# A change to a kernel

A Trainium2 kernel in Tile. Each change is traced through the code before it is run; then its result is given, and at the end why.

## The inputs

From the reference program:

~~~python
D_MODEL = 1024
BATCH = 1
SEQ = 1024
DEPTH = 1
A_HEADS = 8
A_HEAD_DIM = 64
A_WIDTH = A_HEADS * A_HEAD_DIM
IDX_HEADS = 8
IDX_DIM = 32
INDEX_TOPK = 256
SPARSE_Q_BLOCK = 64
N_BUCKETS = 32
MAX_DISTANCE = 128
B_HEADS = 4
B_KEY_DIM = 64
B_VAL_DIM = 128
B_KEY_WIDTH = B_HEADS * B_KEY_DIM
B_WIDTH = B_HEADS * B_VAL_DIM
GATE_RANK = 16
GATE_TEMP = 16.0
GLA_CHUNK = 64
MIX_WIDTH = A_WIDTH + B_WIDTH
PROJ_SPLITS = (A_WIDTH, A_WIDTH, A_WIDTH,
               IDX_HEADS * IDX_DIM, IDX_DIM, IDX_HEADS,
               B_KEY_WIDTH, B_KEY_WIDTH, B_WIDTH,
               GATE_RANK, B_WIDTH)
PROJ_WIDTH = 3 * A_WIDTH + IDX_HEADS * IDX_DIM + IDX_DIM + IDX_HEADS + 2 * B_KEY_WIDTH + B_WIDTH + GATE_RANK + B_WIDTH
N_GROUPS = 4
EXPERTS_PER_GROUP = 8
N_EXPERTS = N_GROUPS * EXPERTS_PER_GROUP
EXPERT_TOPK = 2
D_EXPERT = 256
EPS = 1e-6
kernel_name = "hymba_dsa_gla_hier_moe_layer"
_drawn_inputs = setup_inputs
def setup_inputs(seed: int = 0) -> dict:
    key = jax.random.key(seed)
    ks = jax.random.split(key, 20)
    f32 = jnp.float32
    nrm = lambda k, shape, scale: jax.random.normal(k, shape, f32) * scale
    return {
        "x": nrm(ks[0], (BATCH, SEQ, D_MODEL), 1.0),
        "norm1_g": 1.0 + nrm(ks[1], (DEPTH, D_MODEL), 0.01),
        "w_in": nrm(ks[2], (DEPTH, D_MODEL, PROJ_WIDTH), D_MODEL ** -0.5),
        "q_norm_g": 1.0 + nrm(ks[3], (DEPTH, A_HEAD_DIM), 0.01),
        "k_norm_g": 1.0 + nrm(ks[4], (DEPTH, A_HEAD_DIM), 0.01),
        "rel_bias": nrm(ks[5], (N_BUCKETS, A_HEADS), 0.5),
        "gla_gate_w2": nrm(ks[6], (DEPTH, GATE_RANK, B_KEY_WIDTH), GATE_RANK ** -0.5),
        "gla_gate_b": nrm(ks[7], (DEPTH, B_KEY_WIDTH), 0.1),
        "gla_out_norm_g": 1.0 + nrm(ks[8], (DEPTH, B_VAL_DIM), 0.01),
        "w_out": nrm(ks[9], (DEPTH, MIX_WIDTH, D_MODEL), MIX_WIDTH ** -0.5),
        "norm2_g": 1.0 + nrm(ks[10], (DEPTH, D_MODEL), 0.01),
        "w_router_group": nrm(ks[11], (DEPTH, D_MODEL, N_GROUPS), D_MODEL ** -0.5),
        "b_router_group": nrm(ks[12], (DEPTH, N_GROUPS), 0.01),
        "w_router_expert": nrm(ks[13], (DEPTH, D_MODEL, N_EXPERTS), D_MODEL ** -0.5),
        "b_router_expert": nrm(ks[14], (DEPTH, N_EXPERTS), 0.01),
        "w_exp_gate": nrm(ks[15], (DEPTH, N_EXPERTS, D_MODEL, D_EXPERT), D_MODEL ** -0.5),
        "w_exp_up": nrm(ks[16], (DEPTH, N_EXPERTS, D_MODEL, D_EXPERT), D_MODEL ** -0.5),
        "w_exp_down": nrm(ks[17], (DEPTH, N_EXPERTS, D_EXPERT, D_MODEL), D_EXPERT ** -0.5),
    }
def setup_inputs(seed=0):
    import zlib
    import numpy as np
    out = dict(_drawn_inputs(seed))
    spreads = {}
    factors = {'norm1_g': 2.768,
     'q_norm_g': 8.0,
     'k_norm_g': 8.0,
     'gla_out_norm_g': 4.208,
     'norm2_g': 3.089,
     'b_router_group': 4.868,
     'b_router_expert': 4.497}
    for name, (base, spread) in spreads.items():
        noise = np.random.default_rng([zlib.crc32(name.encode()), seed]).standard_normal(out[name].shape)
        drawn = base * np.exp(spread * noise) if base else spread * noise
        out[name] = __import__('jax').numpy.asarray(drawn.astype(out[name].dtype))
    for name, factor in factors.items():
        out[name] = (out[name] * factor).astype(out[name].dtype)
    return out
~~~

## The kernel

This version passes the check below. Parts that the changes do not touch are left out, as marked.

~~~python
from contextlib import ExitStack
from itertools import chain
from statistics import NormalDist
import numpy as np
import concourse.bass as bass
import concourse.tile as tile
from concourse import mybir
from concourse._compat import with_exitstack
F32 = mybir.dt.float32
F32R = mybir.dt.float32r
F16 = mybir.dt.float16
BF = mybir.dt.bfloat16
I32 = mybir.dt.int32
U8 = mybir.dt.uint8
AF = mybir.ActivationFunctionType
OP = mybir.AluOpType
AX = mybir.AxisListType
PSUM = bass.MemoryType.PSUM
DRAM = bass.MemoryType.DRAM
P = 128
S = 1024
D = 1024
NT = S // P
KC = D // P
EPS = 1e-6
QA, KA, VA, IQ, GLR, QB, KB, VB, RG = 0, 512, 1024, 1536, 2856, 1832, 2088, 2344, 2872
TOPK = 256
TARGET = 252.0
NSEARCH = 7
NEG = -1e30
MARK = -3e38
OUTSIDE = -2e38
MARK_T = -2.5e38
CAP = 96
NE = 32
WBUFS = 9
XBUFS = 2
MT = 1
H2 = 2
STEPS = (4, 9, 24, 45, 46)
SPLIT0 = "GVGGGGGG"
AHEAD = (1, 5)
SLT = 3
DEEP = 2
RING = (4, 8)
YBUFS = 1
FIRST = 1
LASTK = 4
LASTD = 512
SPLIT1 = "VVVVVVGV"
AFTER = (4, 5, 6, 7)
OPER = 22
OPO = 1
SLOPE = ((), (1.0, 0.0), (1.0, 0.0), (1.0, 0.0))
ROOM = (2.2, 2.8, 3.3, 3.3)
OROOM = (0, 0, 0, 6000, 6000, 6000, 6000, 6000, 0)
H2T = 1
GBUFS = 9
LOG_FLOOR = -21.0 * 16.0
LEVELS = (64, 32, 16, 8)
BUCKET_START = [0, 1, 2, 3, 4, 5, 6, 7, 8, 9, 10, 11, 12, 13, 14, 15, 16, 19, 21, 24, 27, 31, 35, 40, 46, 52, 59,
                67, 77, 87, 99, 113]
CF_ZQ = 0
CF_CS = CF_ZQ + 6
CF_TOK = CF_CS + 6
CF_IOTA8 = CF_TOK + NT
CF_FILL = CF_IOTA8 + 8
CF_STEP = CF_FILL + NT
CF_IDENT = CF_STEP + 4
CF_EPS = CF_IDENT + P
CF_N = CF_EPS + 2
CH_TRI = 0
CH_ONE = P
CH_IOTA = 2 * P
CH_N = CH_IOTA + NE
def constants():
    cf = np.zeros((P, CF_N), np.float32)
    dist = np.maximum(255 - np.arange(384), 0)
    bucket = np.searchsorted(np.array(BUCKET_START), dist, side="right") - 1
    cb = np.zeros((P, 384), np.float32)
    cb[bucket, np.arange(384)] = 1.0
    cb[31] -= 1.0
    nd = NormalDist()
    for j in range(6):
        for p in range(P):
            n = (j + 2) * P + p + 1
            z = nd.inv_cdf(1.0 - TARGET / (n + 0.5))
            cf[p, CF_ZQ + j] = z
            cf[p, CF_CS + j] = 1.0 / (n * nd.pdf(z))
    ar = np.arange(P)
    cf[:, CF_TOK:CF_TOK + NT] = ar[:, None] + P * np.arange(NT)[None]
    cf[:, CF_IOTA8:CF_IOTA8 + 8] = np.arange(8)[None]
    cf[:, CF_FILL:CF_FILL + NT] = CAP - 1 - ar[:, None] - P * np.arange(NT)[None]
    cf[:, CF_STEP:CF_STEP + 4] = 32.0 * np.arange(4)[None]
    cf[:, CF_IDENT:CF_IDENT + P] = np.eye(P)
    cf[:, CF_EPS:CF_EPS + 2] = EPS, 64 * EPS
    ch = np.zeros((P, CH_N), np.float32)
    ch[:, CH_TRI:CH_TRI + P] = ar[:, None] < ar[None]
    ch[:, CH_ONE:CH_ONE + P] = 1.0
    ch[:, CH_IOTA:CH_IOTA + NE] = np.arange(NE)[None]
    cm = np.zeros((P, 5, P), np.float32)
    s, t = ar[:, None], ar[None]
    for i, h in enumerate(LEVELS):
        cm[:, i] = (s // (2 * h) == t // (2 * h)) & (s % (2 * h) < h) & (t % (2 * h) >= h)
    cm[:, 4] = (s // 8 == t // 8) & (s <= t)
    return np.concatenate([cf, ch, cm.reshape(P, 5 * P), cb], axis=1)
@with_exitstack
def layer(ctx, tc, x, norm1_g, w_in, q_norm_g, k_norm_g, rel_bias, gla_gate_w2, gla_gate_b, gla_out_norm_g, w_out,
          norm2_g, w_router_group, b_router_group, w_router_expert, b_router_expert, w_exp_gate, w_exp_up,
          w_exp_down, con, out, dbg={}):
    nc = tc.nc
    V, A, G, T = nc.vector, nc.scalar, nc.gpsimd, nc.tensor
    def dump(name, ap):
        if name in dbg:
            nc.sync.dma_start(dbg[name], ap)
    def f32(ap):
        return ap.bitcast(F32)
    A.preload_act_table_set("natural_log_exp_and_others")
    const = ctx.enter_context(tc.tile_pool(name="const", bufs=1, side="left"))
    p_psum = ExitStack()
    psum = p_psum.enter_context(tc.tile_pool(name="psum", bufs=2, space=PSUM))
    n_mm, n_tp = 3, 2
    dram = ctx.enter_context(tc.tile_pool(name="dram", bufs=1, space=DRAM))
    def ps_pj():
        return psum.tile([P, 512], F32, tag="pj", name="pj", bufs=2)
    def ps_tp():
        return psum.tile([P, 4, P], F32, tag="tp", name="tp", bufs=n_tp)
    def ps_mm():
        return psum.tile([P, 512], F32, tag="mm", name="mm", bufs=n_mm)
    def ps_po():
        return psum.tile([P, 512], F32, tag="po", name="po", bufs=1)
    def rsqrt(pool, y, ss, scale, bias, n, eng=None):
        e = eng or V
        u = pool.tile([P, n], F32, name="rs_u", tag=f"rs_u{n}")
        w = pool.tile([P, n], F32, name="rs_w", tag=f"rs_w{n}")
        A.activation(w, ss, AF.Ln, scale=scale, bias=eps[bias])
        A.activation(w, w, AF.Exp, scale=-0.5)
        e.tensor_scalar(u, ss, -0.5 * scale, -0.5 * bias, op0=OP.mult, op1=OP.add)
        if n == 1 and not eng:
            V.scalar_tensor_tensor(u, w, u, w, op0=OP.mult, op1=OP.mult)
        else:
            e.tensor_tensor(u, u, w, op=OP.mult)
            e.tensor_tensor(u, u, w, op=OP.mult)
        if eng:
            e.tensor_scalar(u, u, 1.5, None, op0=OP.add)
            e.tensor_tensor(y, w, u, op=OP.mult)
        else:
            V.scalar_tensor_tensor(y, u, 1.5, w, op0=OP.add, op1=OP.mult)
    cf = const.tile([P, CF_N], F32, name="cf")
    nc.sync.dma_start(cf, con[:, :CF_N])
    ident = cf[:, CF_IDENT:CF_IDENT + P]
    eps = {EPS: cf[:, CF_EPS:CF_EPS + 1], 64 * EPS: cf[:, CF_EPS + 1:CF_EPS + 2]}
    ch = const.tile([P, CH_N], F16, name="ch")
    g1 = const.tile([P, KC], F32, name="g1")
    gvo = const.tile([P, 1], F32, name="gvo")
    gb = const.tile([P, 2], F32, name="gb")
    rb = const.tile([32, 8], F32, name="rb")
    gqk = const.tile([P, 1], F32, name="gqk")
    gk_ = const.tile([P, 1], F32, name="gk_")
    rstd = const.tile([P, NT], F32, name="rstd")
    nrstd = const.tile([P, NT], F32, name="nrstd")
    ssq = const.tile([P, NT], F32, name="ssq")
    small = const
    h2d = dram.tile([S, D + NE], F32, name="h2d")
    skew = dram.tile([8, P, 384], F32, name="skew")
    mixd = [dram.tile([P, KC, P], F32, name=f"mixd{t}") for t in range(NT)]
    rtp = ctx.enter_context(tc.tile_pool(name="rtp", bufs=1, side="left"))
    sel = rtp.tile([P, NT, NE], F16, name="sel")
    gates_k = rtp.tile([P, NT, NE], F32, name="gates_k")
    p_mask = ExitStack()
    mkp = p_mask.enter_context(tc.tile_pool(name="mkp", bufs=1, side="left"))
    gm = mkp.tile([P, 5, P], U8, name="gm")
    w2 = mkp.tile([16, 256], F32, name="w2")
    glr = mkp.tile([P, NT, 16], F32, name="glr")
    maskb = mkp.tile([P, NT * (NT + 1) // 2 * P], BF, name="maskb")
    def mask(t, a=0, b=None):
        o = t * (t + 1) // 2 * P
        return maskb[:, o + a:o + ((t + 1) * P if b is None else b)]
    p_h = ExitStack()
    hp = p_h.enter_context(tc.tile_pool(name="hp", bufs=NT, side="right"))
    wp = p_h.enter_context(tc.tile_pool(name="wp", bufs=WBUFS, side="right"))
    hT = []
    p2 = ExitStack()
    gqp = p2.enter_context(tc.tile_pool(name="gqp", bufs=10, side="right"))
    p1 = ExitStack()
    scp = p1.enter_context(tc.tile_pool(name="scp", bufs=1, side="left"))
    acc = {t: scp.tile([P, (t + 1) * P], F32, name=f"acc{t}") for t in range(2, NT)}
    p1b = ExitStack()
    idp = p1b.enter_context(tc.tile_pool(name="idp", bufs=2, side="left"))
    p1c = ExitStack()
    w1p = p1c.enter_context(tc.tile_pool(name="w1p", bufs=1, side="right"))
    def load_w(pieces, pool=None, width=384):
        wh, wl = [], []
        for kk in range(0, KC, 2):
            raw = wp.tile([P, 2, 384], F32, tag="wr", name="wr", bufs=3)[:, :, :width]
            o = 0
            for c, n in pieces:
                nc.sync.dma_start(raw[:, :, o:o + n],
                                  w_in[0, kk * P:(kk + 2) * P, c:c + n].rearrange("(k p) c -> p k c", p=P))
                o += n
            for k in range(2):
                a = (pool or wp).tile([P, width], F32R, tag=f"wh{kk + k}" if pool else "wh", name="wh")
                b = (pool or wp).tile([P, width], F32R, tag=f"wl{kk + k}" if pool else "wl", name="wl")
                A.activation(a, raw[:, k], AF.Copy)
                (V if pool else G).tensor_tensor(b, raw[:, k], f32(a), op=OP.subtract)
                wh.append(a)
                wl.append(b)
        return wh, wl
    def project_steps(t, w, done, width=384):
        wh, wl = w
        ps = ps_pj()
        for k in range(KC):
            hh, hl = hT[t][:, 0, k], hT[t][:, 1, k]
            for i, (x_, y_) in enumerate(((hh, wh), (hh, wl), (hl, wh))):
                T.matmul(ps[:, :width], x_, y_[k], start=(k == 0 and i == 0), stop=(k == KC - 1 and i == 2))
                if k == KC - 1 and i == 2:
                    done(ps)
                yield width * 0.43
    def project(t, w, width=384):
        out_ = []
        for _ in project_steps(t, w, out_.append, width):
            pass
        return out_[0]
    def prepare(t):
        xt = idp.tile([P, D], F32, name="xt", tag="big", bufs=3)
        nc.sync.dma_start(xt, x[0, t * P:(t + 1) * P])
        hT.append(hp.tile([P, 2, KC, P], F32R, name="hT", tag="hT"))
        sq = idp.tile([P, D], BF, name="sq", tag="sq", bufs=1)
        for hf in range(2):
            tp = ps_tp()
            for k in range(4):
                T.transpose(tp[:, k], xt[:, (hf * 4 + k) * P:(hf * 4 + k + 1) * P], ident)
            hi, lo = (hT[t][:, i, hf * 4:hf * 4 + 4] for i in range(2))
            xs = idp.tile([P, 4, P], F32, name="xs", tag="xs")
            V.tensor_tensor(xs, tp, g1[:, hf * 4:hf * 4 + 4, None].to_broadcast([P, 4, P]), op=OP.mult)
            A.activation(hi, xs, AF.Copy)
            V.tensor_tensor(lo, xs, f32(hi), op=OP.subtract)
        c = slice(t, t + 1)
# ... lines 239 to 254 left out
    k4T = idp.tile([P, S], F32R, name="k4T", bufs=1)
    iww = idp.tile([P, NT, 8], F32, name="iww", bufs=1)
    q4Ts = {}
    prs = {}
    def index_evac(t, pj):
        pr = prs[t] = idp.tile([P, 312], F32, name="pr", tag="pr")
        A.activation(pr, pj[:, :312], AF.Copy, scale=rstd[:, t:t + 1])
        V.tensor_scalar(iww[:, t], pr[:, 288:296], 0.0625, None, op0=OP.mult)
    def index_operands(t):
        pr = prs[t]
        k4 = idp.tile([P, 2, 2, 32], F32R, name="k4", tag="k4")
# ... lines 266 to 274 left out
        q4 = idp.tile([P, 8, 2, 2, 32], F32R, name="q4", tag="q4", bufs=1)
# ... lines 276 to 280 left out
        q4T = idp.tile([P, 8, P], F32R, name="q4T", tag="q4T", bufs=3)
# ... lines 282 to 288 left out
    def score_steps(t):
        q4T = q4Ts[t]
        L = (t + 1) * P
        for h in range(8):
            rl = idp.tile([P, S], F32, name="rl", tag="big", bufs=3)
# ... lines 294 to 307 left out
    def qkv_load(p):
        c = p * P
        return load_w([(QB + c, P), (KB + c, P), (VB + 2 * c, P)])
    def vr_load(p):
        c = p * P
        return load_w([(VB + 2 * c + P, P), (RG + 2 * c, 2 * P)])
    def evac_qkv(p, t, pj):
        gq[p, t] = gqp.tile([P, 384], F32, name="gq", tag="gq", bufs=GBUFS)
        A.activation(gq[p, t], pj[:, :384], AF.Copy, scale=rstd[:, t:t + 1])
    def evac_vr(p, t, pj):
        g = pools["gvp"].tile([P, 384], F32, name="gv", tag="gv", bufs=GBUFS)
        gv[p, t] = g
        A.activation(g[:, :P], pj[:, :P], AF.Copy, scale=rstd[:, t:t + 1])
        e = g[:, P:]
        A.activation(e, pj[:, P:384], AF.Exp, scale=nrstd[:, t:t + 1])
        A.activation(e, e, AF.Ln, bias=1.0)
        A.activation(e, e, AF.Exp, scale=-1.0)
        V.scalar_tensor_tensor(e, pj[:, P:384], rstd[:, t:t + 1], e, op0=OP.mult, op1=OP.mult)
    def project_qkv(p, t, w):
        evac_qkv(p, t, project(t, w))
    def project_vr(p, t, w):
        evac_vr(p, t, project(t, w))
    for t in range(2, NT):
        prepare(t)
    craw = idp.tile([P, CH_N + 5 * P], F32, name="craw", tag="big", bufs=3)
# ... lines 333 to 335 left out
    def filler():
# ... lines 337 to 343 left out
        pools["gvp"] = p2.enter_context(tc.tile_pool(name="gvp", bufs=1, side="right"))
# ... lines 345 to 360 left out
    with tc.manual_schedule(engines={mybir.EngineType.PE}):
        fill = filler()
        complete = 3
        for t in range(2, NT):
            while complete < t:
                complete = max(complete, next(fill)[1])
            for room in score_steps(t):
                while room > 0:
                    ns, c = next(fill)
                    room -= ns
                    complete = max(complete, c)
        for _ in fill:
            pass
    gvp = pools["gvp"]
    bsk = wp.tile([P, 2, 384], F32, tag="wr", name="bsk", bufs=3)
# ... lines 376 to 383 left out
    glp = p2.enter_context(tc.tile_pool(name="glp", bufs=1, side="right"))
    srp = p1.enter_context(tc.tile_pool(name="srp", bufs=2, side="left"))
    st = {n: srp.tile([P, 6], F32, name="st_" + n, bufs=1) for n in
          "s1 s2 mean sd v c lo hi clo chi num den w tmp".split()}
    gei = srp.tile([P, 6], I32, name="gei", bufs=1)
    lti = srp.tile([P, 6], I32, name="lti", bufs=1)
    for t in range(2, NT):
        j = t - 2
        m = t * P
        jk = srp.tile([P, S], F32, name="jk", tag="jk")
        A.activation(jk[:, :m], acc[t][:, :m], AF.Copy, accum_out=st["s1"][:, j:j + 1])
        jk = srp.tile([P, S], F32, name="jk", tag="jk")
# ... lines 396 to 410 left out
    def search(it):
        for t in range(2, NT):
            j = t - 2
            jk = srp.tile([P, S], F32, name="jk", tag="jk")
# ... lines 415 to 439 left out
    nbad = const.tile([P, 1], F32, name="nbad")
    def search_end():
# ... lines 442 to 448 left out
        zero = srp.tile([P, P], F32, name="zero", tag="zero", bufs=1)
# ... lines 450 to 456 left out
    def make_mask(t):
        j = t - 2
        L = (t + 1) * P
        m8 = srp.tile([P, 8], F32, name="m8", tag="m8")
        k8 = srp.tile([P, 8], F32, name="k8", tag="k8")
        kp = srp.tile([P, 8], I32, name="kp", tag="kp")
        b1 = srp.tile([P, S], F32, name="b1", tag="jk")
# ... lines 464 to 469 left out
        b2 = srp.tile([P, S], F32, name="b2", tag="jk")
        V.match_replace(b2[:, :L], k8, b1[:, :L], MARK)
        V.tensor_scalar(mask(t), b2[:, :L], MARK_T, -NEG, op0=OP.is_gt, op1=OP.mult)
    st_s = [glp.tile([P, P], F32, name=f"st_s{p}") for p in range(2)]
    at = [glp.tile([P, 2, 2, P], F32, name=f"at{i}") for i in range(1)]
    for a in at:
        G.memset(a, 0.0)
    def halves(ap, h):
        v = ap.rearrange("p a t -> p (a t)").rearrange("p (n s) -> p n s", s=2 * h)
        return v[:, :, :h], v[:, :, h:]
    def by_head():
        return [ps_mm()[:, :2 * P].rearrange("p (i t) -> p i t", i=2) for _ in range(2)]
    stage, gla_out = {}, {}
    def run(g):
        for _ in g:
            pass
    def weave(main, fill):
        room = 0
        for ns in main:
            room += ns
            while room > 0:
                ns = next(fill, None)
                if ns is None:
                    room = 0
                    break
                room -= ns
    def gla1(p, u):
        ts = (2 * u, 2 * u + 1)
# ... lines 498 to 501 left out
        qk = glp.tile([P, 4, P], F32, name="qk", tag="qk", bufs=2)
# ... lines 503 to 507 left out
        glT = glp.tile([16, 2, P], F32, name="glT", tag="glT")
# ... lines 509 to 512 left out
        zb = glp.tile([P, 2, P], F32, name="zb", tag="zb")
        l = glp.tile([P, 2, P], F32, name="l", tag="l")
# ... lines 515 to 521 left out
        b = glp.tile([P, 2, P], F32, name="b", tag="b")
        bc = glp.tile([P, 2, P], F32, name="bc", tag="bc")
# ... lines 524 to 526 left out
        dd = glp.tile([P, 6, 2, P], F32, name="dd", tag="dd", bufs=2)
# ... lines 528 to 537 left out
        en = glp.tile([P, 2, P], F32, name="en", tag="en", bufs=2)
        A.activation(en, dd[:, 5], AF.Exp, scale=-0.0625)
        A.activation(dd, dd, AF.Exp, scale=0.0625)
        eb = glp.tile([P, 2, P], F32, name="eb", tag="eb", bufs=2)
        A.activation(eb, b, AF.Exp, scale=0.0625)
        el = glp.tile([P, 2], F32, name="el", tag="el", bufs=2)
# ... lines 544 to 555 left out
    def gla2(p, u):
# ... lines 557 to 575 left out
        kt = glp.tile([P, 2, P], F32, name="kt", tag="kt")
        A.activation(kt, tk[:, 0:2], AF.Copy)
        yield 400
        po = by_head()
# ... lines 580 to 595 left out
        ms = glp.tile([P, 4], F32, name="ms", tag="ms")
        sq = glp.tile([P, P], F32, name="gsq", tag="gsq")
# ... lines 598 to 601 left out
        o = glp.tile([P, 4, P], F32, name="o", tag="qk", bufs=2).rearrange("p (i h) d -> p i h d", i=2)
# ... lines 603 to 606 left out
        def finish():
            tp = ps_tp()
            for i in range(2):
                for h in range(2):
                    T.transpose(tp[:, 2 * i + h], o[:, i, h], ident)
            oT = glp.tile([P, 4, P], F32, name="oT", tag="qk", bufs=2)
            A.activation(oT, tp, AF.Copy, scale=gvo)
            for i, t in enumerate(ts):
                nc.sync.dma_start(mixd[t][:, 4 + 2 * p:6 + 2 * p], oT[:, 2 * i:2 * i + 2])
        gla_out[p] = finish
    run(gla1(0, 0))
    search(0)
    search(1)
    w = qkv_load(1)
    run(gla1(0, 1))
    for u in range(4):
        run(gla2(0, u))
        project_qkv(1, 2 * u, w)
        project_qkv(1, 2 * u + 1, w)
        if u < 2:
            search(2 * u + 2)
            search(2 * u + 3)
            run(gla1(0, u + 2))
        elif u == 2:
            search(6)
            search_end()
            run(gla1(1, 0))
    gla_out.pop(0)()
    run(gla1(1, 1))
    make_mask(2)
    make_mask(3)
    make_mask(4)
    w = vr_load(1)
    for t in range(4):
        project_vr(1, t, w)
    for t in range(5, NT):
        make_mask(t)
    nb16 = const.tile([P, 1], F16, name="nb16")
    V.tensor_copy(nb16, nbad)
    pf = ps_pj()
    T.matmul(pf[0:1, 0:1], nb16, ch[:, CH_ONE:CH_ONE + 1], start=True, stop=True)
    flag = const.tile([1, 1], I32, name="flag")
    V.tensor_copy(flag, pf[0:1, 0:1])
    rv = nc.vector.value_load(flag[0:1, 0:1], min_val=0, max_val=6 * P)
    with tc.If(rv > 0):
        for t in range(2, NT):
            m8 = srp.tile([P, 8], F32, name="fm8", tag="m8")
            for i in range(TOPK // 8):
                V.max(m8, acc[t])
                V.match_replace(acc[t], m8, acc[t], MARK)
            V.tensor_scalar(mask(t), acc[t], MARK_T, -NEG, op0=OP.is_gt, op1=OP.mult)
    p1.close()
    p_att = ExitStack()
    ap1 = p_att.enter_context(tc.tile_pool(name="ap1", bufs=1, side="left"))
    kT = [ap1.tile([P, 2, S], F32R, name="kT0", tag="kT0"), None]
    va = [ap1.tile([P, NT, P], F32, name="va0", tag="va0"), None]
    bts = {}
    def load_bias(p, pool):
        bts[p] = pool.tile([P, 2, 256], F32, name="bt", tag="bt")
        for i in range(2):
            src = bass.AP(tensor=skew.tensor, offset=skew.offset + (2 * p + i) * P * 384 + 127,
                          ap=[[383, P], [1, 256]])
            nc.sync.dma_start(bts[p][:, i], src)
    def a_load(p):
        return load_w([(QA + p * P, P), (KA + p * P, P), (VA + p * P, P)])
    qparts, qk2s = {}, {}
    def attention_norm(p, t, pj):
        qk = ap1.tile([P, 4, 64], F32, name="aqk", tag="aqk")
        A.activation(qk.rearrange("p h d -> p (h d)"), pj[:, :256], AF.Copy, scale=rstd[:, t:t + 1])
        A.activation(va[p % 2][:, t], pj[:, 256:384], AF.Copy, scale=rstd[:, t:t + 1])
        sq = ap1.tile([P, 4, 64], F32, name="asq", tag="asq")
        A.activation(sq, qk, AF.Square)
        sm = ap1.tile([P, 4], F32, name="asm", tag="asm")
        V.tensor_reduce(sm, sq, axis=AX.X, op=OP.add)
        rsqrt(ap1, sm, sm, 1.0 / 64, EPS, 4)
        qk2 = qk2s[p, t] = ap1.tile([P, 4, 2, 64], F32, name="qk2", tag="qk2")
        V.tensor_tensor(qk2, qk[:, :, None, :].to_broadcast([P, 4, 2, 64]),
                        sm[:, :, None, None].to_broadcast([P, 4, 2, 64]), op=OP.mult)
    def attention_operands(p, t):
        qk2 = qk2s.pop((p, t))
        tp = ps_po().rearrange("p (a t) -> p a t", a=4) if OPO else ps_tp()
        for h in range(4):
            T.transpose(tp[:, h], qk2[:, h].rearrange("p a d -> p (a d)"), ident)
        qp = ap1.tile([P, 2, 2, P], F32R, name="qp", tag="qp", bufs=8)
        qparts[p, t] = qp
        A.activation(qp[:, 0], tp[:, 0:2], AF.Copy, scale=gqk)
        V.scalar_tensor_tensor(qp[:, 1], tp[:, 0:2], gqk, f32(qp[:, 0]), op0=OP.mult, op1=OP.subtract)
        dst = kT[p % 2][:, :, t * P:(t + 1) * P]
        A.activation(dst, tp[:, 2:4], AF.Copy)
        V.tensor_tensor(dst[64:128], tp[64:128, 2:4], f32(dst[64:128]), op=OP.subtract)
    def attention_projections(p):
        w = a_load(p)
        for t in range(NT):
            for n, ns in enumerate(project_steps(t, w, lambda ps: attention_norm(p, t, ps))):
                yield ns
                if qk2s and n == OPER:
                    attention_operands(*list(qk2s)[0])
                    yield 440
    def gla_fill(w):
        for t in range(4, NT):
            yield from project_steps(t, w, lambda ps: evac_vr(1, t, ps))
        load_bias(0, ap1)
        yield from attention_projections(0)
    def gla_main():
        for u in range(4):
            for ns in gla2(1, u):
                yield ns * ROOM[u]
            if u < 2:
                yield from gla1(1, u + 2)
    manual = ExitStack()
    manual.enter_context(tc.manual_schedule(engines={mybir.EngineType.PE}))
    fill = gla_fill(w)
    weave(gla_main(), fill)
    run(fill)
    gla_out.pop(1)()
    p2.close()
    ap2 = p_att.enter_context(tc.tile_pool(name="ap2", bufs=1, side="left"))
    kT[1] = ap2.tile([P, 2, S], F32R, name="kT1")
    va[1] = ap2.tile([P, NT, P], F32, name="va1")
    atp = p_att.enter_context(tc.tile_pool(name="atp", bufs=2, side="left"))
    def scores(p, t, i):
        L = (t + 1) * P
        near = min(L, 256)
        far = L - near
        qp = qparts[p, t]
        cb = atp.tile([P, 256], F32, name="cb", tag="cb")
        G.tensor_tensor(cb[:, :near], bts[p][:, i, 256 - near:], mask(t, far, L), op=OP.add)
        z = atp.tile([P, S], F32, name="z", tag="z", bufs=3)
        mx = atp.tile([P, 4], F32, name="mx", tag="mx", bufs=4)
        mn, j = 3e38, 0
        for c, n in key_chunks(t):
            ps = ps_mm()
            T.matmul(ps[:, :n], qp[:, 0, i], kT[p % 2][:, i, c:c + n], start=True, stop=False)
            T.matmul(ps[:, :n], qp[:, 1, i], kT[p % 2][:, i, c:c + n], start=False, stop=True)
            for a, b, add in ((c, min(c + n, far), mask(t)), (max(c, far), c + n, None)):
                if a < b:
                    add_ = mask(t, a, b) if add is not None else cb[:, a - far:b - far]
                    V.tensor_tensor_reduce(z[:, a:b], ps[:, a - c:b - c], add_, 1.0, mn, OP.add, OP.min,
                                           mx[:, j:j + 1])
                    mn, j = mx[:, j:j + 1], j + 1
        A.activation(z[:, :L], z[:, :L], AF.Exp, bias=mn, scale=-1.0, accum_out=mx[:, 3:4])
        V.reciprocal(mx[:, 3:4], mx[:, 3:4])
        V.tensor_scalar(z[:, :L], z[:, :L], mx[:, 3:4], None, op0=OP.mult)
        return z
    def transpose_probs(t, z):
        pt = atp.tile([P, NT, P], F32, name="pt", tag="pt", bufs=3)
        for kb in range(0, t + 1, 4):
            n = min(4, t + 1 - kb)
            tp = ps_tp()
            for j in range(n):
                T.transpose(tp[:, j], z[:, (kb + j) * P:(kb + j + 1) * P], ident)
            if kb == 0:
                A.activation(pt[:, kb:kb + n], tp[:, :n], AF.Copy)
            else:
                V.tensor_copy(pt[:, kb:kb + n], tp[:, :n])
        return pt
    def values(p, t, pts):
        po = ps_po()
        for kb in range(t + 1):
            for i in range(2):
                T.matmul(po[64 * i:64 * i + 64, :P], va[p % 2][:, kb, i * 64:i * 64 + 64], pts[i][:, kb],
                         start=(kb == 0), stop=(kb == t))
        oa = atp.tile([P, P], F32, name="oa", tag="oa")
        A.activation(oa, po[:, :P], AF.Copy)
        nc.sync.dma_start(mixd[t][:, p], oa)
    def attend(sequence, before=None):
        for now in sequence + [None]:
            zs, pts = [], []
            for i in range(2):
                if now:
                    zs.append(scores(*now, i))
                    yield
                if before:
                    pts.append(transpose_probs(before[1], before[2][i]))
                    yield
            if before:
                values(*before[:2], pts)
                yield
            before = now and (*now, zs)
    def attention_main():
        tail = None
        steps = attend([(p, t) for p in range(3) for t in range(NT)] + [(3, t) for t in reversed(range(NT))])
        return steps
    main = attention_main()
    slot = [2] + [5] * 31 + [3]
    for p in range(1, 4):
        fill = attention_projections(p)
        load_bias(p, atp)
        for t in range(NT):
            n = slot[(p - 1) * NT + t]
            room = 0
            for _ in range(n):
                next(main)
                room += (24 * 384 * 0.43 + 440) / n * (SLOPE[p][0] - SLOPE[p][1] * t)
                while room > 0:
                    ns = next(fill, None)
                    if ns is None:
                        break
                    room -= ns
        run(fill)
    attention_operands(3, NT - 1)
    p_h.close()
    p_mx = ExitStack()
    mxp = p_mx.enter_context(tc.tile_pool(name="mxp", bufs=2, side="right"))
    woh, wol, p6s = {}, {}, []
    for c in (1, 0):
        p6s.append(ExitStack())
        wop = p6s[-1].enter_context(tc.tile_pool(name=f"wop{c}", bufs=1, side="right"))
        for k in range(KC):
            woh[k, c] = wop.tile([P, 512], F32R, name=f"woh{k}_{c}")
            wol[k, c] = wop.tile([P, 512], F32R, name=f"wol{k}_{c}")
    g2b = mxp.tile([P, D], F32, name="g2b", bufs=1)
    g2 = mxp.tile([P, KC], F32, name="g2", bufs=1)
    wr = mxp.tile([P, KC, 36], F32, name="wr", bufs=1)
    rbias = mxp.tile([P, 36], F32, name="rbias", bufs=1)
    for k in range(KC):
        wraw = mxp.tile([P, D], F32, name="wraw", tag="xt2", bufs=XBUFS)
        nc.sync.dma_start(wraw, w_out[0, k * P:(k + 1) * P])
        for c in range(2):
            half = wraw[:, c * 512:c * 512 + 512]
            A.activation(woh[k, c], half, AF.Copy)
            (G if k % 3 == 2 else V).tensor_tensor(wol[k, c], half, f32(woh[k, c]), op=OP.subtract)
    nc.sync.dma_start(g2b, norm2_g.to_broadcast([P, D]))
    with nc.allow_non_contiguous_dma("small parameter"):
        nc.sync.dma_start(g2, norm2_g[0].rearrange("(k p) -> p k", p=P))
        nc.sync.dma_start(wr[:, :, 0:4], w_router_group[0].rearrange("(k p) g -> p k g", p=P))
        nc.sync.dma_start(wr[:, :, 4:36], w_router_expert[0].rearrange("(k p) g -> p k g", p=P))
    nc.sync.dma_start(rbias[:, 0:4], b_router_group.to_broadcast([P, 4]))
    nc.sync.dma_start(rbias[:, 4:36], b_router_expert.to_broadcast([P, NE]))
    V.tensor_tensor(wr, wr, g2[:, :, None].to_broadcast([P, KC, 36]), op=OP.mult)
    tri, one = ch[:, CH_TRI:CH_TRI + P], ch[:, CH_ONE:CH_ONE + P]
    lacc = rtp.tile([P, 8, 4, 2, 3], F32, name="lacc")
    count = rtp.tile([P, NE], F16, name="count")
    pos = rtp.tile([P, NT, NE], F32, name="pos")
    ne = rtp.tile([P, NE], F32, name="ne")
    mine = rtp.tile([P, NE], I32, name="mine")
    idx = rtp.tile([P, NE], I32, name="idx")
    def positions(j, t):
        pl = ps_mm()
        T.matmul(pl[:, 64:64 + NE], tri, sel[:, t], start=True, stop=(j == 0))
        if j:
            T.matmul(pl[:, 64:64 + NE], one, count, start=False, stop=True)
        return pl
    def list_slots(j, t, pl, free):
        slot = mxp.tile([P, NE], F32, name="slot", tag="slot", bufs=1)
        V.scalar_tensor_tensor(slot, free, cf[:, CF_FILL + j:CF_FILL + j + 1], pl[:, 64:64 + NE], op0=OP.mult,
                               op1=OP.add)
        ge = mxp.tile([P, 4, NE], F16, name="lge", tag="lge", bufs=1)
        V.tensor_tensor(ge, slot[:, None, :].to_broadcast([P, 4, NE]),
                        cf[:, CF_STEP:CF_STEP + 4, None].to_broadcast([P, 4, NE]), op=OP.is_ge)
        low = mxp.tile([P, NE], F16, name="low", tag="low", bufs=1)
        V.scalar_tensor_tensor(slot, ge[:, 1], -32.0, slot, op0=OP.mult, op1=OP.add)
        V.scalar_tensor_tensor(slot, ge[:, 2], -32.0, slot, op0=OP.mult, op1=OP.add)
        V.tensor_scalar(low, slot, 1000.0, None, op0=OP.min)
        return ge, low
    def list_places(low):
        bb = mxp.tile([P, NE, 32], F16, name="bb", tag="bb", bufs=1)
        V.tensor_tensor(bb, low[:, :, None].to_broadcast([P, NE, 32]),
                        ch[:, None, CH_IOTA:CH_IOTA + 32].to_broadcast([P, NE, 32]), op=OP.is_equal)
        return bb
    def list_products(pl, bb, aa):
        plv = pl[:, 128:320].rearrange("p (b i s g) -> p b i s g", b=8, i=4, s=2)
        for b in range(8):
            T.matmul(plv[:, b], bb[:, 4 * b:4 * b + 4].rearrange("p e l -> p (e l)"),
                     aa[:, :, :, 4 * b:4 * b + 4].rearrange("p s g i -> p i s g"), start=True, stop=True)
        return plv
    def extend_count(j, t):
        if j:
            V.tensor_tensor(count, count, sel[:, t], op=OP.add)
        else:
            V.tensor_copy(count, sel[:, t])
    def extend_lists(j, t):
        pl = positions(j, t)
        extend_count(j, t)
        free = mxp.tile([P, NE], F32, name="free", tag="free", bufs=1)
        V.tensor_scalar(free, sel[:, t], -1.0, 1.0, op0=OP.mult, op1=OP.add)
        ge, low = list_slots(j, t, pl, free)
        V.tensor_copy(pos[:, t], pl[:, 64:64 + NE])
        bb = list_places(low)
        V.tensor_scalar(ge, ge, cf[:, CF_TOK + t:CF_TOK + t + 1], None, op0=OP.mult)
        aa = mxp.tile([P, 2, 3, NE], F16, name="aa", tag="aa", bufs=1)
        V.tensor_tensor(aa[:, 1], ge[:, 0:3], ge[:, 1:4], op=OP.subtract)
        V.tensor_tensor(aa[:, 0], aa[:, 1], sel[:, t, None, :].to_broadcast([P, 3, NE]), op=OP.mult)
        V.tensor_tensor(aa[:, 1], aa[:, 1], aa[:, 0], op=OP.subtract)
        yield
        plv = list_products(pl, bb, aa)
        if j:
            V.tensor_tensor(lacc, lacc, plv, op=OP.add)
        else:
            V.tensor_copy(lacc, plv)
    xts, mixed, halves = {}, {}, 0
    def project_out(t):
        xt = xts[t] = mxp.tile([P, D], F32, name="xt2", tag="xt2", bufs=XBUFS)
        nc.sync.dma_start(xt, x[0, t * P:(t + 1) * P])
        mt = mxp.tile([P, KC, P], F32, name="mt", tag="mt", bufs=MT)
        mixed[t] = nc.sync.dma_start(mt, mixd[t])
        mhl = []
        for hf in range(2):
            m = mxp.tile([P, 2, 4, P], F32R, name="mhl", tag="mhl", bufs=2)
            A.activation(m[:, 0], mt[:, 4 * hf:4 * hf + 4], AF.Copy)
            (G if hf else V).tensor_tensor(m[:, 1], mt[:, 4 * hf:4 * hf + 4], f32(m[:, 0]), op=OP.subtract)
            mhl.append(m)
        for c in range(2):
            ps = ps_pj()
            cols = xt[:, c * 512:c * 512 + 512]
            for k in range(KC):
                m = mhl[k // 4]
                for i, (lhs, w) in enumerate(((m[:, 0], woh), (m[:, 0], wol), (m[:, 1], woh))):
                    T.matmul(ps, lhs[:, k % 4], w[k, c], start=(k == 0 and i == 0),
                             stop=(k == KC - 1 and i == 2))
                    if i == 2 and k == KC - 1:
                        nonlocal halves
                        halves += 1
                        n = 256 if c and t == order[-1] else 512
                        for a in range(0, 512, n):
                            V.tensor_tensor(cols[:, a:a + n], ps[:, a:a + n], cols[:, a:a + n], op=OP.add)
                        if c:
                            nc.sync.dma_start(out[0, t * P:(t + 1) * P], xt)
                    yield
    def transposed(x2, h2T, c, n):
        tp = ps_tp()
        for k in range(n):
            T.transpose(tp[:, k], x2[:, (c + k) * P:(c + k + 1) * P], ident)
        A.activation(h2T[:, c:c + n], tp[:, :n], AF.Copy)
    def router(pr, h2T, ks):
        for k in ks:
            T.matmul(pr[:, :36], h2T[:, k], wr[:, k], start=(k == 0), stop=(k == KC - 1))
    def route_tiles():
        h2T = mxp.tile([P, KC, P], F32, name="h2T", tag="h2T", bufs=H2T)
        h2 = mxp.tile([P, D + NE], F32, name="h2", tag="h2", bufs=H2)
        sm = mxp.tile([P, 16], F32, name="sm", tag="sm")
        lg = mxp.tile([P, 40], F32, name="lg", tag="lg")
        G.memset(lg[:, 4:8], OUTSIDE)
        return h2T, h2, sm, lg
    def select(t, pr, sm, lg):
        V.scalar_tensor_tensor(lg[:, 0:4], pr[:, 0:4], sm[:, 0:1], rbias[:, 0:4], op0=OP.mult, op1=OP.add)
        V.scalar_tensor_tensor(lg[:, 8:40], pr[:, 4:36], sm[:, 0:1], rbias[:, 4:36], op0=OP.mult, op1=OP.add)
        m8 = mxp.tile([P, 8], F32, name="gm8", tag="gm8")
        V.max(m8, lg[:, 0:8])
        V.memset(m8[:, 1:8], -MARK)
        mr = mxp.tile([P, 8], F32, name="mr", tag="mr")
        V.match_replace(mr, m8, lg[:, 0:8], MARK)
        V.tensor_scalar(mr, mr, MARK_T, NEG, op0=OP.is_gt, op1=OP.mult)
        em = mxp.tile([P, 4, 8], F32, name="em", tag="em")
        V.tensor_tensor(em, lg[:, 8:40].rearrange("p (g e) -> p g e", g=4), mr[:, 0:4, None].to_broadcast([P, 4, 8]),
                        op=OP.add)
        emf = em.rearrange("p g e -> p (g e)")
        k8 = mxp.tile([P, 8], F32, name="gk8", tag="gk8")
        V.max(k8, emf)
        V.memset(k8[:, 2:8], -MARK)
        mr2 = mxp.tile([P, NE], F32, name="mr2", tag="mr2")
        V.match_replace(mr2, k8, emf, MARK)
        V.tensor_scalar(sel[:, t], mr2, MARK_T, None, op0=OP.is_lt)
        return m8, k8, emf
    def exponentials(m8, k8, emf, lg, sm):
        V.tensor_scalar(sm[:, 3:4], k8[:, 0:1], -1.0, None, op0=OP.mult)
        V.tensor_scalar(sm[:, 1:2], m8[:, 0:1], -1.0, None, op0=OP.mult)
        eg = mxp.tile([P, 4], F32, name="eg", tag="eg")
        ex = mxp.tile([P, NE], F32, name="ex", tag="ex")
        A.activation(ex, emf, AF.Exp, bias=sm[:, 3:4])
        A.activation(eg[:, 0:2], k8[:, 0:2], AF.Exp, bias=sm[:, 3:4], accum_out=sm[:, 4:5])
        A.activation(eg, lg[:, 0:4], AF.Exp, bias=sm[:, 1:2], accum_out=sm[:, 2:3])
        return ex
    def route(t):
        x2 = xts[t]
        h2T, h2, sm, lg = route_tiles()
        for hf in range(2):
            half = slice(512 * hf, 512 * hf + 512)
            transposed(x2, h2T, 4 * hf, 4)
            A.activation(h2[:, half], x2[:, half], AF.Square, accum_out=sm[:, 6 + hf:7 + hf])
            yield
        V.tensor_tensor(sm[:, 0:1], sm[:, 6:7], sm[:, 7:8], op=OP.add)
        pr = ps_mm()
        router(pr, h2T, range(KC))
        rsqrt(mxp, sm[:, 0:1], sm[:, 0:1], 1.0 / D, EPS, 1)
        m8, k8, emf = select(t, pr, sm, lg)
        V.scalar_tensor_tensor(h2[:, :D], x2, sm[:, 0:1], g2b, op0=OP.mult, op1=OP.mult)
        ex = exponentials(m8, k8, emf, lg, sm)
# ... lines 985 to 989 left out
    def finish_route(j, t):
# ... lines 991 to 1003 left out
        junk = mxp.tile([P, D], F32, name="junk", tag="xt2", bufs=XBUFS)
# ... lines 1005 to 1007 left out
        w = mxp.tile([P, 1], F32, name="rs_wl", tag="rs_wl", bufs=1)
        u = mxp.tile([P, 1], F32, name="rs_ul", tag="rs_ul", bufs=1)
# ... lines 1010 to 1020 left out
        free = mxp.tile([P, NE], F32, name="free", tag="free", bufs=1)
        V.tensor_scalar(free, sel[:, t], -1.0, 1.0, op0=OP.mult, op1=OP.add)
        by = mxp.tile([P, 2, NE], F16, name="by", tag="by", bufs=1)
# ... lines 1024 to 1030 left out
        aa = mxp.tile([P, 2, 3, NE], F16, name="aa", tag="aa", bufs=1)
        gd = mxp.tile([P, 3, NE], F16, name="gd", tag="gd", bufs=1)
# ... lines 1033 to 1059 left out
    def load(dst, src, deep=DEEP):
        ins = nc.sync.dma_start(dst, src)
        if len(loads) >= deep:
            tc.add_manual_dep(ins.ins, loads[-deep].ins.name, mybir.DependencyInfo(
                mybir.DependencyClass.Sync, mybir.DependencyReason.DATA), reason="in flight")
        loads.append(ins)
    def load_up(e):
        wgu = ewps[e % 5 == 4].tile([P, KC, 2, 256], F32, name="wgu", tag="wgu")
        n = KC if e < NE - 1 else LASTK
        for k in range(0, KC, n):
            for i, w in enumerate((w_exp_gate, w_exp_up)):
                load(wgu[:, k:k + n, i], w[0, e, k * P:(k + n) * P].rearrange("(k p) f -> p k f", p=P),
                     DEEP * KC // n if k else DEEP)
        return wgu
    def load_down(e):
        wd = ewps[2 * (e % 5 == 4)].tile([P, 2, D], F32, name="wd", tag="wd")
        n = D if e < NE - 1 else LASTD
        for c in range(0, D, n):
            load(wd[:, :, c:c + n], w_exp_down[0, e, :, c:c + n].rearrange("(c p) d -> p c d", p=P),
                 DEEP if e < NE - 1 else DEEP * KC // LASTK)
        return wd
    raws = {}
    def routed():
        for j, t in enumerate(order[:-1]):
            yield from route(t)
            yield
            yield from extend_lists(j, t)
            yield
        yield from finish_route(NT - 1, order[-1])
# ... lines 1089 to 1091 left out
    def finish():
        for j, t in enumerate(order):
            for n, _ in enumerate(project_out(t)):
                yield 216
                if n in STEPS and (j or n == STEPS[-1]):
                    next(side)
                    yield 500
    fill = finish()
    for j in range(NT + 1):
        room = 0
        n = slot[3 * NT + j]
        for _ in range(n):
            if next(main, 1) is None:
                room += OROOM[j] / n
            while room > 0:
                room -= next(fill)
    p_att.close()
    p_mask.close()
    ewps.append(p7.enter_context(tc.tile_pool(name="ewp", bufs=4, side="left")))
    def split_up(wgu, parts, engines):
        for k in range(KC):
            split(wgu[:, k].rearrange("p a f -> p (a f)"), parts, engines[k])
            yield
    def split_down(wd, parts, engines):
        for i in range(4):
            split(wd[:, i // 2, i % 2 * 512:i % 2 * 512 + 512], parts, engines[i])
            yield
    def split(u, parts, engine):
        nonlocal split_count
        pool = spls[split_count % sum(RING) >= RING[0]]
        split_count += 1
        hi = pool.tile([P, 512], F32R, name="ehi", tag="ehi")
        lo = pool.tile([P, 512], F32R, name="elo", tag="elo")
        A.activation(hi, u, AF.Copy)
        (G if engine == "G" else V).tensor_tensor(lo, u, f32(hi), op=OP.subtract)
        parts.append((hi, lo))
    spls, parts0, split_count = [], [], 0
    for _ in fill:
# ... lines 1130 to 1133 left out
        if halves == 2 * NT - 1 and not spls:
            p6s.pop().close()
            ewps.append(p7.enter_context(tc.tile_pool(name="ewx", bufs=1, side="left")))
            raws[4] = [load_up(4)]
            spls.append(p7.enter_context(tc.tile_pool(name="ring0", bufs=RING[0], side="left")))
# ... lines 1139 to 1142 left out
    spls.append(p7.enter_context(tc.tile_pool(name="ring1", bufs=RING[1], side="left")))
# ... lines 1144 to 1151 left out
    psum = p_psum.enter_context(tc.tile_pool(name="psum3", bufs=2, space=PSUM))
    n_mm, n_tp = 4, 2
    over = rtp.tile([1, 1], F32, name="over")
    V.tensor_reduce(over, ne[0:1], axis=AX.X, op=OP.max)
    overi = rtp.tile([1, 1], I32, name="overi")
# ... lines 1157 to 1159 left out
    ewps.append(p8.enter_context(tc.tile_pool(name="ewy", bufs=1, side="right")))
    exp_ = p8.enter_context(tc.tile_pool(name="exp", bufs=2, side="right"))
    def three(ps, x, y, first, last):
        T.matmul(ps, x[0], y[0], start=first, stop=False)
        T.matmul(ps, x[0], y[1], start=False, stop=False)
        T.matmul(ps, x[1], y[0], start=False, stop=last)
    def split_tokens(x, n):
        x["xT"] = exp_.tile([P, 2, KC, n], F32R, name="xT", tag="xT")
        for hf in range(2):
# ... lines 1169 to 1174 left out
            if hf and "e" in x:
                x["gate"] = exp_.tile([P, 1], F32, name="gate", tag="gate", bufs=3)[:n]
                G.tensor_copy(x["gate"], x["xg"][:n, D + x["e"]:D + x["e"] + 1])
            yield
    def up(x, n):
        pu = ps_pj()
        for k in range(KC):
            three(pu[:n], (x["xT"][:, 0, k], x["xT"][:, 1, k]), x["parts"][k], k == 0, k == KC - 1)
            if k == KC - 1:
                sl = x["sl"] = exp_.tile([P, 256], F32, name="sl", tag="sl")
                A.activation(sl[:n], pu[:n, 0:256], AF.Silu)
                V.scalar_tensor_tensor(sl[:n], sl[:n], x["gate"], pu[:n, 256:512], op0=OP.mult, op1=OP.mult)
            yield
    def down(x, n, store):
# ... lines 1189 to 1191 left out
        hTt = exp_.tile([P, 2, 2, n], F32R, name="hTt", tag="hTt")
# ... lines 1193 to 1195 left out
        y = exp_.tile([P, D], F32, name="y", tag="y", bufs=YBUFS)
# ... lines 1197 to 1205 left out
    def fetch(e):
        xg = exp_.tile([P, D + NE], F32, name="xg", tag="xg", bufs=3)
        ins = G.indirect_dma_start(out=xg[:CAP], out_offset=None, in_=h2d[:],
                                   in_offset=bass.IndirectOffsetOnAxis(ap=idx[:CAP, e:e + 1], axis=0))
        return {"xg": xg, "e": e, "ins": ins}
    def store_to(e):
        def store(y):
            G.indirect_dma_start(out=out[0], out_offset=bass.IndirectOffsetOnAxis(ap=idx[:CAP, e:e + 1], axis=0),
                                 in_=y[:CAP], in_offset=None, compute_op=OP.add)
        return store
# ... lines 1216 to 1270 left out
    exp_ = p7.enter_context(tc.tile_pool(name="exp_all", bufs=2, side="right"))
    nov = nc.values_load(overi[0:1, 0:1], min_val=0, max_val=S)
    god = dram.tile([NE, P, NT], F32, name="god")
    with tc.If(nov > CAP):
        gov = exp_.tile([P, NE, NT], F32, name="gov", bufs=1)
# ... lines 1276 to 1279 left out
        with tc.For_i(0, NE, 1) as e:
            wgu = ewps[0].tile([P, KC, 2, 256], F32, name="wgu", tag="wgu")
            nc.sync.dma_start(wgu[:, :, 0], w_exp_gate[0, bass.ds(e, 1)].rearrange("o (k p) f -> p (o k) f", p=P))
            nc.sync.dma_start(wgu[:, :, 1], w_exp_up[0, bass.ds(e, 1)].rearrange("o (k p) f -> p (o k) f", p=P))
            wd = ewps[0].tile([P, 2, D], F32, name="wd", tag="wd")
# ... lines 1285 to 1288 left out
            ge = exp_.tile([P, NT], F32, name="ge", tag="ge")
            nc.sync.dma_start(ge, god[bass.ds(e, 1)].rearrange("o p t -> p (o t)"))
            for t in range(NT):
                x["xg"] = exp_.tile([P, D + NE], F32, name="xg", tag="xg", bufs=3)
                nc.sync.dma_start(x["xg"][:, :D], h2d[t * P:(t + 1) * P, :D])
                def store(y, t=t):
                    G.dma_start(out[0, t * P:(t + 1) * P], y, accum_op=OP.add)
# ... lines 1296 to 1301 left out
def key_chunks(t):
    L = (t + 1) * P
    if L <= 512:
        return [(0, L)]
    first = 384 if L in (640, 896) else 512
    return [(0, first), (first, L - first)]
_INS = ['x', 'norm1_g', 'w_in', 'q_norm_g', 'k_norm_g', 'rel_bias', 'gla_gate_w2', 'gla_gate_b', 'gla_out_norm_g',
        'w_out', 'norm2_g', 'w_router_group', 'b_router_group', 'w_router_expert', 'b_router_expert', 'w_exp_gate',
        'w_exp_up', 'w_exp_down']
def kernel(**inputs):
# ... lines 1312 to 1316 left out
    for name, a in named:
        arrays[f"in_{name}_dram"] = a
        args.append(nc.dram_tensor(f"in_{name}_dram", a.shape, mybir.dt.from_np(a.dtype), kind="ExternalInput").ap())
    args.append(nc.dram_tensor("out_0_dram", (1, S, D), F32, kind="ExternalOutput").ap())
# ... lines 1321 to 1325 left out
~~~

## The check

Each version is built for the chip and then run in the instruction-level simulator with its race detector on. The run must end, and the outputs must be finite and agree with the reference within bounds. A version can fail by a data race, a semaphore race, a deadlock, NaN or inf, wrong values, a read of memory that it has not written, or a refusal by the build. The simulator fills memory that was never written with NaN and refuses most reads of bytes that still belong to an earlier tile. Tile gives a tile its slot at its first write; tiles of one tag take their slots in the order in which the code first writes them, while other ready work may be reordered; a deadlock over slots is found when the kernel is built.

## Change 1, to the kernel above

~~~diff
--- before.py
+++ after.py
@@ -51,7 +51,7 @@
 AFTER = (4, 5, 6, 7)
 OPER = 22
 OPO = 1
-SLOPE = ((), (1.0, 0.0), (1.0, 0.0), (1.0, 0.0))
+SLOPE = ((), (1.8, 0.2), (1.8, 0.2), (1.8, 0.2))
 ROOM = (2.2, 2.8, 3.3, 3.3)
 OROOM = (0, 0, 0, 6000, 6000, 6000, 6000, 6000, 0)
 H2T = 1
~~~

### Trace

1. The single hunk alters `SLOPE`: entries 1 to 3 go from (1.0, 0.0) to (1.8, 0.2). It scales `room`, which decides how many steps of `attention_projections(p)` are written after each `next(main)`. Nothing is resized. What moves is the order of writes touching tags `qp` (8 slots), `po` (1 bank, as `OPO = 1`), `pj`, `qk2`, and the tiles `kT[p%2]`, `va[p%2]`.

2. Cost of the fill. Each projection matmul yields 384*0.43 = 165.12, and 24 of them make 3962.88. After the 23rd (`n == OPER`, 22) `attention_operands` of the previous tile runs and yields 440. A tile therefore costs 4402.88. In fill p=1, tile 0 carries operands (0,7), and tile j+1 carries operands (1,j) at position 4402.88(j+1) + 3797.76.

3. Order of main. `slot` gives 2 steps for t=0: the two `scores` of (0,0). Each later trip t takes 5 steps: scores(0,t,0), transpose(0,t-1), scores(0,t,1), transpose(0,t-1), values(0,t-1). `values` takes `ps_po()`, and so does `attention_operands`. PE is inside `manual_schedule`, entered before `gla_main`, so its order is the written order.

4. Before the change: each trip adds one tile of room. Operands (1,j) fall at 0.86 of tile j+1, which is step 5 of trip j+1, after the scores of (0,j). The `qp` slot can be free by then without later PE work.

5. After the change, p=1, with `room = 0` at each trip.
   - Trip 0 adds 7925.18; the fill stops at the next boundary, 8035.52.
   - Trip 1 adds 1408.92 per step. Operands (1,0) at 8200.64 come in step 1, and (1,1) at 12603.52 in step 4, after scores(0,1,1). It ends at 15190.08.
   - Trip 2 adds 1232.81 per step. Operands (1,2) at 17006.40 come in step 2, before scores(0,2,1). It ends at 21409.28, just short of operands (1,3).

6. Does trip 2 already block? `qp(1,2)` needs the slot of `qp(0,2)`, which scores(0,2,1) still reads. Between them on PE stand only fill matmuls and a `tp` transpose; no `ps_po()` is requested before step 3. Other engines may reorder ready work, so scores(0,2,1) runs and frees the slot. This one clears.

7. Trip 3 adds 1056.69 per step. Operands (1,3) come in step 1; again scores(0,3,1) follows in step 3 before any `po` request. Operands (1,4) at 25812.16 lie above step 4's 25636.04, so they come in step 5, after values(0,2). The fill ends at 26747.52.

8. Trip 4 adds 880.58 per step: 27628.1, 28508.7, 29389.3, 30269.8. Its scores(0,4,1) in step 3 free the slot for (1,4). Operands (1,5) sit at 26417.28 + 3797.76 = 30215.04, so 54.8 of room is left in step 4 and they are written there. Values(0,3) is step 5, and scores(0,5,0) is trip 5.

9. Who can free what? `qp` has 8 slots, holding (0,5), (0,6), (0,7) and (1,0) to (1,4). `A.activation(qp[:, 0], tp[:, 0:2], ...)` for (1,5) must wait for (0,5), whose readers are the scores of trip 5. That `tp` holds the single `po` bank until the activation and the vector operation have read it. The matmuls of values(0,3) need that bank and precede scores(0,5) on PE. Circle: values(0,3), `po`, qp(1,5), qp(0,5), scores(0,5), values(0,3). Reordering on A or V cannot open it, since PE order is fixed.

10. Remaining place: `va`. For p=2, trip 0 has 1585.04 per step, so by step 3 room totals 4755.1, above the 4237.76 before the 24th matmul. `attention_norm(2,0)` then overwrites `va[0][:, 0]` before values(0,7) in step 5 reads it. Under 1.0, four steps give 3522.3, and the write came after. That would be wrong values, but only if a schedule existed.

11. Space, shapes and operands do not change. Omitted lines do not enter this loop. The slot cycle at p=1 is certain and is found while the kernel is built; the `va` overwrite would only show in a run. The forecast is a deadlock.

Verdict before the run: it deadlocks (chance of passing: 3 in 100).

### Result

The version deadlocked.

~~~text
DeadlockException: Deadlock detected!
Tile wh_5613 (needed by I-5615, InstActivation from kernel.py::204) is waiting for a slot of tag 'wh' (without tag= or offset=, a tile's tag is its name) of pool 'wp' (bufs=9); all of that tag's slots are held by wh_4732, wh_4736, wh_4744, wh_4748, wh_4756, wh_4760, wh_4768, wh_4772, wh_5609.
Tile wr_5641 (needed by I-5642, InstDMACopy from kernel.py::198) is waiting for a slot of tag 'wr' (without tag= or offset=, a tile's tag is its name) of pool 'wp' (bufs=3); all of that tag's slots are held by wr_5605, wr_5617, wr_5629.
Tile bt_6514 (needed by I-6515, InstDMACopy from kernel.py::669) is waiting for a slot of tag 'bt' (without tag= or offset=, a tile's tag is its name) of pool 'atp' (bufs=2); all of that tag's slots are held by bt_4714, bt_5591.
Tile cb_5429 (needed by I-5430, InstTensorTensor from kernel.py::733) is waiting for a slot of tag 'cb' (without tag= or offset=, a tile's tag is its name) of pool 'atp' (bufs=2); all of that tag's slots are held by cb_5334, cb_5368.
Tile po_5301 (needed by I-5302, InstMatmult from kernel.py::767) is waiting for a slot of tag 'po' (without tag= or offset=, a tile's tag is its name) of pool 'psum' (bufs=1); all of that tag's slots are held by po_5291.
Tile qp_5296 (needed by I-5297, InstActivation from kernel.py::692) is waiting for a slot of tag 'qp' (without tag= or offset=, a tile's tag is its name) of pool 'ap1' (bufs=8); all of that tag's slots are held by qp_4600, qp_4671, qp_4805, qp_4879, qp_4950, qp_5025, qp_5114, qp_5200.
If the tiles on a line above must be live at the same time, raise bufs= for their tag or give some of them another tag.
  line 1321, in kernel: with tile.TileContext(nc, schedule_with_timeline_sim=True) as tc:
~~~

## Why change 1 failed

Another version passed the same check. Against the failing version:

~~~diff
--- before.py
+++ after.py
@@ -50,8 +50,8 @@
 SPLIT1 = "VVVVVVGV"
 AFTER = (4, 5, 6, 7)
 OPER = 22
-OPO = 1
-SLOPE = ((), (1.8, 0.2), (1.8, 0.2), (1.8, 0.2))
+OPO = 0
+SHARE = (None,) + ((.95,1.55,1.3,1.2,1.1,.8,.6,.5),) * 3
 ROOM = (2.2, 2.8, 3.3, 3.3)
 OROOM = (0, 0, 0, 6000, 6000, 6000, 6000, 6000, 0)
 H2T = 1
@@ -797,7 +797,7 @@
             room = 0
             for _ in range(n):
                 next(main)
-                room += (24 * 384 * 0.43 + 440) / n * (SLOPE[p][0] - SLOPE[p][1] * t)
+                room += (24 * 384 * 0.43 + 440) / n * SHARE[p][t]
                 while room > 0:
                     ns = next(fill, None)
                     if ns is None:
~~~

Cause: raising `SLOPE` moves `attention_operands(1, 5)` ahead of the last readers of the `qp` slot it needs. Trip 4 starts at 26747.52 and gains 880.58 per step. Step 4 reaches 30269.8, past 30215.04, so the operands are written before `values(0, 3)` in step 5 and before the scores of (0,5) in trip 5.

The message fits. The ninth tile, `qp_5296`, waits on the activation while eight are held; by the order of writing these are likely (0,5) to (0,7) and (1,0) to (1,4). With `OPO = 1` its transposes fill `po_5291`, the only `po` slot, which stays held until the activation and vector reads are done. `po_5301`, at the matmul in `values`, waits for it. PE is in `manual_schedule`, so scores(0,5), written later, cannot overtake. The `wh`, `wr`, `bt` and `cb` waits are likely consequences.

The rule is the code's fixed PE order plus the slot limits in the message. Both hunks cure it: `OPO = 0` takes these transposes off `po`, and `SHARE` sums to 6.1 tiles through trip 4, before (1,5) at about 6.86. Either alone: not run. In the passing kernel 1.0 tile per trip put (1,j) in trip j+1, after the scores of (0,j).

The trace in hindsight. Steps 8 and 9 decided it: the arithmetic places (1,5) in step 4 of trip 4 with 54.8 of room left, and the circle through `po` and `qp` is the one in the last two lines of the message. The recount agrees with steps 2 to 5, 7 and 8.

Step 6 is false in "and a `tp` transpose": step 2's transpose precedes that step's fill, so only fill matmuls stand between operands (1,2) and scores(0,2,1). Its conclusion holds.

Step 10's early overwrite of `va[0][:, 0]` recounts correctly (4755.1 against 4237.76), but not run, since no program was built. The passing version lacks it: 0.95 of 4402.88 is 4182.7, so trip 0 stops short of that write. No step rested on left-out lines.

To carry over. When a pacing constant moves filler work in a fixed PE order, step the room counter through each trip and check that every rotating slot's last reader is written before any PE request for a bank the waiting tile's producer holds.
